# A change to a kernel

A Trainium2 kernel in raw Bass. Each change is traced through the code before it is run; then its result is given, and at the end why.

## The inputs

From the reference program:

~~~python
D_MODEL = 2048
BATCH = 1
SEQ = 256
DEPTH = 1
CHUNK = 64
D_MIX = D_MODEL
D_MLSTM = D_MIX // 2
MLSTM_HEADS = 4
MLSTM_HEAD_DIM = D_MLSTM // MLSTM_HEADS
D_LRU = D_MIX - D_MLSTM
LRU_BLOCKS = 8
LRU_BLOCK_DIM = D_LRU // LRU_BLOCKS
LRU_CONV = 4
LRU_C = 8.0
D_FF = 5632
FFN_CONV = 3
EPS = 1e-6
PROJ_COLS = 4 * D_MLSTM + 2 * MLSTM_HEADS + 2 * D_LRU
kernel_name = "hymba_mlstm_rglru_convffn"
_drawn_inputs = setup_inputs
def setup_inputs(seed: int = 0) -> dict:
    key = jax.random.key(seed)
    ks = jax.random.split(key, 24)
    f32 = jnp.float32
    def nrm(k, shape, scale):
        return jax.random.normal(k, shape, f32) * scale
    x = jax.random.normal(ks[0], (BATCH, SEQ, D_MODEL), f32)
    norm_mix_g = 1.0 + nrm(ks[1], (DEPTH, D_MODEL), 0.02)
    w_in = nrm(ks[2], (DEPTH, D_MODEL, PROJ_COLS), D_MODEL ** -0.5)
    i_bias = nrm(ks[3], (DEPTH, MLSTM_HEADS), 0.1)
    f_bias = jnp.linspace(3.0, 6.0, MLSTM_HEADS, dtype=f32)[None, :] + nrm(ks[4], (DEPTH, MLSTM_HEADS), 0.1)
    b_gate_m = jnp.concatenate([i_bias, f_bias], axis=-1)
    mlstm_norm_g = 1.0 + nrm(ks[5], (DEPTH, MLSTM_HEADS, MLSTM_HEAD_DIM), 0.02)
    lru_conv_w = nrm(ks[6], (DEPTH, LRU_CONV, D_LRU), LRU_CONV ** -0.5)
    lru_conv_b = nrm(ks[7], (DEPTH, D_LRU), 0.01)
    lru_wa = nrm(ks[8], (DEPTH, LRU_BLOCKS, LRU_BLOCK_DIM, LRU_BLOCK_DIM), LRU_BLOCK_DIM ** -0.5)
    lru_ba = nrm(ks[9], (DEPTH, D_LRU), 0.01)
    lru_wx = nrm(ks[10], (DEPTH, LRU_BLOCKS, LRU_BLOCK_DIM, LRU_BLOCK_DIM), LRU_BLOCK_DIM ** -0.5)
    lru_bx = nrm(ks[11], (DEPTH, D_LRU), 0.01)
    u = jax.random.uniform(ks[12], (DEPTH, D_LRU), f32, 0.9, 0.999)
    a_base = u ** (1.0 / LRU_C)
    lru_lambda = jnp.log(a_base) - jnp.log1p(-a_base)
    w_out = nrm(ks[13], (DEPTH, D_MIX, D_MODEL), D_MIX ** -0.5)
    norm_ffn_g = 1.0 + nrm(ks[14], (DEPTH, D_MODEL), 0.02)
    w_up = nrm(ks[15], (DEPTH, D_MODEL, 2 * D_FF), D_MODEL ** -0.5)
    ffn_conv_w = nrm(ks[16], (DEPTH, FFN_CONV, D_FF), FFN_CONV ** -0.5)
    ffn_conv_b = nrm(ks[17], (DEPTH, D_FF), 0.01)
    w_down = nrm(ks[18], (DEPTH, D_FF, D_MODEL), D_FF ** -0.5)
    norm_final_g = 1.0 + nrm(ks[19], (D_MODEL,), 0.02)
    return {"x": x, "norm_mix_g": norm_mix_g, "w_in": w_in, "b_gate_m": b_gate_m,
            "mlstm_norm_g": mlstm_norm_g, "lru_conv_w": lru_conv_w, "lru_conv_b": lru_conv_b,
            "lru_wa": lru_wa, "lru_ba": lru_ba, "lru_wx": lru_wx, "lru_bx": lru_bx,
            "lru_lambda": lru_lambda, "w_out": w_out, "norm_ffn_g": norm_ffn_g, "w_up": w_up,
            "ffn_conv_w": ffn_conv_w, "ffn_conv_b": ffn_conv_b, "w_down": w_down,
            "norm_final_g": norm_final_g}
def setup_inputs(seed=0):
    import zlib
    import numpy as np
    out = dict(_drawn_inputs(seed))
    spreads = {}
    factors = {'norm_mix_g': 3.001,
     'mlstm_norm_g': 18.877,
     'lru_conv_b': 3.18,
     'lru_ba': 39.115,
     'lru_bx': 29.799,
     'norm_ffn_g': 3.978,
     'ffn_conv_b': 24.074,
     'norm_final_g': 8.469}
    for name, (base, spread) in spreads.items():
        noise = np.random.default_rng([zlib.crc32(name.encode()), seed]).standard_normal(out[name].shape)
        drawn = base * np.exp(spread * noise) if base else spread * noise
        out[name] = __import__('jax').numpy.asarray(drawn.astype(out[name].dtype))
    for name, factor in factors.items():
        out[name] = (out[name] * factor).astype(out[name].dtype)
    return out
~~~

## The kernel

This version passes the check below. Parts that the changes do not touch are left out, as marked.

~~~python
from contextlib import ExitStack
import concourse.bass as bass
from concourse import mybir
F32 = mybir.dt.float32
F32R = mybir.dt.float32r
ALU = mybir.AluOpType
ACT = mybir.ActivationFunctionType
P = 128
D = 2048
S = 256
KT = D // P
ROWS = S // P
H = 4
# ... lines 14 to 18 left out
D_FF = 5632
FT = D_FF // P
# ... lines 21 to 23 left out
RING = 4
CH = 4
COLS = 256
HALF = CH * COLS
BANK = 512
MIX_GROUPS = 6
OUT_BODIES = KT // RING
UP_ITERS = D_FF // COLS
DOWN_BODIES = FT // RING
G_MIX = 0
G_OUT = G_MIX + H * MIX_GROUPS
G_UP = G_OUT + 2 * OUT_BODIES
G_DOWN = G_UP + 2 * UP_ITERS
G_END = G_DOWN + 2 * DOWN_BODIES
NOT_BANKED = 2 * OUT_BODIES
# ... lines 39 to 46 left out
PAR_GATE = PAR_FFN + FT * FFN_PAR
NPAR = PAR_GATE + 1
F_ROW = 32
# ... lines 50 to 55 stand in the diff
    def __init__(self, sem, base, names):
        self.sem, self.base, self.names = sem, base, names.split()
        self.n = len(self.names)
    def after(self, name, i=0):
# ... lines 60 to 66 stand in the diff
        def sb(name, shape, dt=F32, where=ctx):
            return where.enter_context(nc.sbuf_tensor(name, shape, dt))
        xres = sb("xres", [P, ROWS, D])
        xn = sb("xn", [P, ROWS, D])
# ... lines 71 to 73 left out
        aT = sb("aT", [P, RING, 2, S], F32R)
        par = sb("par", [P, NPAR])
        cst = sb("cst", [P, NCONST])
# ... lines 77 to 83 stand in the diff
        gate_cols = ExitStack()
        gwh = sb("gwh", [P, KT, P], F32R, where=gate_cols)
        gwl = sb("gwl", [P, KT, P], F32R, where=gate_cols)
        gate_cols.close()
        mixer = ExitStack()
        mixT = sb("mixT", [P, KT, S], where=mixer)
# ... lines 90 to 97 stand in the diff
        den = sb("den", [P, S], where=mixer)
        hT = sb("hT", [P, 2, S], where=mixer)
        hsq = sb("hsq", [P, 2, S], where=mixer)
# ... lines 101 to 114 left out
        hg = sb("hg", [P, 2 * H], where=mixer)
        gates = ExitStack()
        grow = sb("grow", [64, S], where=gates)
        gtmp = sb("gtmp", [64, S], where=gates)
        logf = sb("logf", [H, S], where=gates)
        fsum = sb("fsum", [H, S], where=gates)
        gdif = sb("gdif", [H, S], where=gates)
        neg = sb("neg", [H, 2, S], where=gates)
# ... lines 123 to 125 left out
        act = sb("act", [P, FT, S], where=ffn)
        fg = sb("fg", [P, 2, S + FTAPS - 1], where=ffn)
        fc = sb("fc", [P, 2, S], where=ffn)
# ... lines 129 to 134 stand in the diff
        x_landed = [sem(f"x_landed{n}") for n in range(2 * ROWS)]
        par_landed = sem("par_landed")
# ... lines 137 to 142 stand in the diff
        unit_used = sem("unit_used")
        group_free = sem("group_free")
        half_copied = sem("half_copied")
        a_hi_ready = sem("a_hi_ready")
        a_lo_ready = sem("a_lo_ready")
        stored = sem("stored")
# ... lines 149 to 175 stand in the diff
        def after(eng, steps, name, i=0):
            eng.wait_ge(steps.sem, steps.after(name, i))
        def did(ins, steps, name, seen={}):
            key = id(steps)
            assert steps.names[seen.get(key, 0) % steps.n] == name, (name, steps.names[seen.get(key, 0) % steps.n])
            seen[key] = seen.get(key, 0) + 1
            ins.then_inc(steps.sem, 1)
        block = ctx.enter_context(nc.Block())
        @block.sync
        def _(sp):
            xv = x.rearrange("a (r p) (c d) -> (a r) c p d", p=P, c=2)
            for c in range(2):
                for r in range(ROWS):
                    sp.dma_start(xres[:, r, c * HALF:(c + 1) * HALF], xv[r, c]).then_inc(x_landed[c * ROWS + r], 16)
            def load(group, s, src, dst):
                sp.wait_ge(lo_ready, group * RING + s + 1)
                sp.dma_start(dst, src).then_inc(raw_landed[s], 16)
# ... lines 193 to 198 left out
            def load_body(group, weights, b, half):
                rows = weights.rearrange("(b s p) n -> s p b n", s=RING, p=P)
# ... lines 201 to 206 left out
            def load_head(i, last):
                g0 = i * MIX_GROUPS + 2
                for g, col in enumerate((COL_V, COL_O, COL_XR, COL_GR)):
                    load_group(g0 + g, in_v, i * COLS + col)
                    if g == 1:
                        sp.wait_ge(pe_step, E1.after("lru", i - 1))
                        for n, view in enumerate((wa_v, wx_v)):
                            sp.dma_start(lru_w[:, :, n, :], view[bass.ds(i, 1)].rearrange("i k b j -> k (i b) j")).then_inc(lru_w_landed, 16)
# ... lines 215 to 225 left out
            with sp.Fori(0, UP_ITERS) as j:
                for g in range(2):
                    load_group(j * 2 + (G_UP + g), up_v, j * COLS + g * D_FF)
# ... lines 229 to 240 stand in the diff
            def act_fn(out_, in_, fn=ACT.Copy, **kw):
                return sc.activation(out_, in_, fn, **kw)
            def round_units(group, slots=range(RING)):
                for s in slots:
                    act_e.wait_ge(raw_landed[s], group * 16 + 16)
                    act_e.wait_ge(unit_used, group * RING + s + 1)
                    act_fn(w[:, s, :, 0, :], raw[:, s, :].rearrange("p (c n) -> p c n", c=CH)).then_inc(hi_ready, 1)
            def round_tiles(src, first, slots=range(RING)):
                for s in slots:
                    act_fn(aT[:, s, 0, :], src[:, bass.ds(first + s, 1), :].rearrange("p a n -> p (a n)")).then_inc(a_hi_ready, 1)
            def copy_half(group, pair, dst):
                act_e.wait_ge(unit_used, group * RING + 2 * RING)
                act_fn(dst, ps[:, 2 * pair:2 * pair + 2, 0:COLS]).then_inc(half_copied, 1)
            def squares(A, half, landed):
                for r in range(ROWS):
                    landed(r)
                    cols = slice(half * HALF, (half + 1) * HALF)
                    n = SSQ + half * ROWS + r
                    did(act_fn(xn[:, r, cols], xres[:, r, cols], ACT.Square, accum_out=small[:, n:n + 1]), A, f"sq{half}_{r}")
            def warm_sqrt(A):
                did(act_fn(small[:, WARM:WARM + 1], small[:, C_EPS:C_EPS + 1], ACT.Sqrt), A, "warm")
# ... lines 262 to 267 stand in the diff
                    kt = 2 * b + n
                    ins = act_fn(xT[:, kt, 0, :], ps[:, 4 + b % 4, n * S:(n + 1) * S],
                                 scale=par[:, gains + kt:gains + kt + 1])
                did(ins, A, f"t{b}")
            after(act_e, V0, "start")
# ... lines 273 to 280 stand in the diff
                round_units(0, [s])
            act_e.wait_ge(gate_landed, 16)
            did(act_fn(gwh[:], gw), A0, "gw_hi")
# ... lines 284 to 290 left out
            did(act_fn(grow[:], ps[0:64, B_SC, 0:S]), A0, "gate_half")
            after(act_e, V0, "f_abs")
            did(act_fn(gtmp[F_ROW:F_ROW + H], gtmp[F_ROW:F_ROW + H], ACT.Exp), A0, "f_exp")
# ... lines 294 to 308 stand in the diff
                after(act_e, E1, "pv", i)
                did(act_fn(hsq[:].rearrange("p a t -> p (a t)"), ps[:, B_PV, :], ACT.Square), A1, "hsq")
                round_units(g0 + 3)
                copy_half(g0 + 2, 0, xr[:, :, TAPS - 1:])
                after(act_e, V1, "hvar", i)
                did(act_fn(rstd_h[:], rstd_h[:], ACT.Sqrt, bias=small[:, C_TINY:C_TINY + 1]), A1, "rms_std")
# ... lines 315 to 320 stand in the diff
                               bias=lp[:, 0, bass.ds(i * 2 + n, 1)]), A1, f"r_tanh{n}")
                for n in range(2):
                    did(act_fn(ig[:, n, :], ps[:, B_I, n * S:(n + 1) * S], ACT.Tanh, scale=0.5,
                               bias=lp[:, 1, bass.ds(i * 2 + n, 1)]), A1, f"i_tanh{n}")
                after(act_e, A1, "r_tanh1", i)
                for n in range(2):
                    did(act_fn(lruA[:, n, :], rg[:, n, :], ACT.Exp, scale=lp[:, 2, bass.ds(i * 2 + n, 1)],
                               bias=lp[:, 2, bass.ds(i * 2 + n, 1)]), A1, f"lru_a{n}")
                for n in range(2):
# ... lines 330 to 337 stand in the diff
                if not last:
                    round_units(g0 + 5)
                after(act_e, V1, "gq", i)
# ... lines 341 to 348 left out
            def contraction(src, first_group, bodies, A, V):
                for half in range(2):
                    base = first_group + half * bodies + 1
                    if half == 1:
                        for s in range(RING):
                            round_units(base, [s])
                            round_tiles(src, RING, [s])
                        warm_sqrt(A)
                        squares(A, 0, lambda r: after(act_e, V, f"out0_{r}"))
                    with act_e.Fori(half, bodies - 1) as b:
                        for s in range(RING):
                            round_units(b + base, [s])
                            round_tiles(src, b * RING + RING, [s])
                    for s in range(RING):
                        if base + bodies - 1 < G_END:
                            round_units(base + bodies - 1, [s])
                        if half == 0:
                            round_tiles(src, 0, [s])
# ... lines 367 to 373 stand in the diff
                copy_half(group, 0, fg[:, :, FTAPS - 1:])
                after(act_e, V3, "c1_2", j)
                did(act_fn(fs[:], fc[:], ACT.Silu), A3, "silu")
            round_units(G_UP + 1)
            gate_post(G_UP, 0)
            with act_e.Fori(0, UP_ITERS - 1) as j:
                round_units(j * 2 + (G_UP + 2))
                act_e.wait_ge(dve_step, V3.after("act", j - 1))
# ... lines 382 to 389 left out
            contraction(act, G_DOWN, DOWN_BODIES, A4, V4)
            squares(A4, 1, lambda r: after(act_e, V4, f"out1_{r}"))
            std(A4, V4)
# ... lines 393 to 399 stand in the diff
            def split_units(group, slots=range(RING)):
                for s in slots:
                    dve.wait_ge(hi_ready, group * RING + s + 1)
                    v.tensor_tensor(w[:, s, :, 1, :], raw[:, s, :].rearrange("p (c n) -> p c n", c=CH),
                                    w[:, s, :, 0, :], ALU.subtract).then_inc(lo_ready, 1)
            def split_tiles(src, first, count, slots=range(RING)):
                for s in slots:
                    dve.wait_ge(a_hi_ready, count + s + 1)
                    v.tensor_tensor(aT[:, s, 1, :], src[:, bass.ds(first + s, 1), :].rearrange("p a n -> p (a n)"),
                                    aT[:, s, 0, :], ALU.subtract).then_inc(a_lo_ready, 1)
            def add_half(n, pair, dst):
                dve.wait_ge(half_copied, n + 1)
                v.tensor_tensor(dst, ps[:, 2 * pair:2 * pair + 2, COLS:2 * COLS], dst, ALU.add).then_inc(group_free, 1)
            def norm_scale(A, V):
# ... lines 414 to 418 left out
                after(dve, A, "std")
                did(v.reciprocal(small[:, RSTD:RSTD + ROWS], small[:, STD:STD + ROWS]), V, "rstd")
                after(dve, V, "rstd")
# ... lines 422 to 431 stand in the diff
                    kt = 2 * b + n
                    ins = v.scalar_tensor_tensor(out=xT[:, kt, 1, :], in0=ps[:, 4 + b % 4, n * S:(n + 1) * S],
                                                 scalar=par[:, gains + kt:gains + kt + 1], in1=xT[:, kt, 0, :],
                                                 op0=ALU.mult, op1=ALU.subtract)
                did(ins, V, f"t{b}")
            v.memset(small[:], 0.0).then_inc(lo_ready, RING)
            dve.wait_ge(lo_ready, RING)
            v.memset(small[:, C_EPS + 1:C_EPS + 2], 0.0).then_inc(group_free, FREE_AT_START)
            v.memset(ones[:], 1.0)
# ... lines 441 to 447 stand in the diff
                split_units(0, [s])
            after(dve, A0, "gw_hi")
            did(v.tensor_tensor(gwl[:], gw, gwh[:], ALU.subtract), V0, "gw_lo")
# ... lines 451 to 462 left out
            did(v.tensor_scalar(lp[:, 0:2, :], lru_par[:, 5:7, :], 0.5, None, ALU.mult), V0, "half_bias")
            after(dve, V0, "half_bias")
            did(v.tensor_scalar(lp[:, 3, :], lp[:, 3, :], LRU_C / 2, None, ALU.mult), V0, "nc_col")
            did(v.tensor_scalar(hg[:], par[:, PAR_HEAD:PAR_HEAD + 2 * H], 0.5, None, ALU.mult), V0, "hg")
# ... lines 467 to 470 left out
            did(v.tensor_tensor(grow[:], ps[0:64, B_SC, S:2 * S], grow[:], ALU.add), V0, "gate_sum")
            after(dve, V0, "gate_sum")
            did(v.tensor_scalar(grow[:], grow[:], par[0:64, PAR_GATE:PAR_GATE + 1], None, ALU.add), V0, "gate_bias")
            after(dve, V0, "gate_bias")
            did(v.tensor_scalar(gtmp[frow], grow[frow], -1.0, None, ALU.mult), V0, "f_neg")
            after(dve, V0, "f_neg")
            did(v.tensor_tensor(gtmp[frow], gtmp[frow], grow[frow], ALU.min), V0, "f_abs")
# ... lines 478 to 482 left out
            did(v.tensor_tensor_scan(fsum[:], one_row, logf[:], 0.0, ALU.mult, ALU.add), V0, "fsum")
            after(dve, V0, "fsum")
            did(v.tensor_tensor(gdif[:], grow[0:H], fsum[:], ALU.subtract), V0, "gdif")
            after(dve, V0, "gdif")
            did(v.tensor_tensor_scan(logf[:], one_row, gdif[:], 0.0, ALU.mult, ALU.max), V0, "cmax")
            after(dve, V0, "cmax")
            did(v.tensor_scalar(neg[:, 0, :], logf[:], -1.0, None, ALU.mult), V0, "neg_M")
            after(dve, V0, "neg_M")
            did(v.tensor_tensor(neg[:, 1, :], neg[:, 0, :], fsum[:], ALU.subtract), V0, "neg_m")
            after(dve, V0, "neg_m")
            did(v.tensor_scalar(neg[:, 1, :], neg[:, 1, :], FLOOR_LN, None, ALU.min), V0, "neg_clip")
            split_units(2)
            add_half(1, 1, kT[:])
# ... lines 496 to 504 stand in the diff
                g0 = i * MIX_GROUPS + 2
                def lpar(n, k):
# ... lines 507 to 517 stand in the diff
                did(v.scalar_tensor_tensor(out=pT[:], in0=ps[:, B_SC, 0:3 * P], scalar=DH ** -0.5, in1=decay[:],
                                           op0=ALU.mult, op1=ALU.mult), V1, "pT")
                split_units(g0 + 2)
# ... lines 521 to 527 stand in the diff
                chain("den")
                did(v.scalar_tensor_tensor(out=den[:], in0=den[:], scalar=EPS, in1=den[:], op0=ALU.mult, op1=ALU.mult), V1, "dsq")
                split_units(g0 + 3)
# ... lines 531 to 551 left out
                chain("og")
                for n in range(2):
                    did(v.scalar_tensor_tensor(out=mixT[:, bass.ds(i * 2 + n, 1), :].rearrange("p a t -> p (a t)"),
# ... lines 555 to 560 stand in the diff
                did(v.tensor_tensor(lruH[:], lruA[:], lruA[:], ALU.mult), V1, "asq")
                after(dve, A1, "lru_t1", i)
# ... lines 563 to 570 stand in the diff
                for n in range(2):
                    did(v.tensor_tensor_scan(lruH[:, n, :], lruA[:, n, :], lruU[:, n, :], 0.0, ALU.mult, ALU.add),
                        V1, f"scan{n}")
# ... lines 574 to 585 left out
                did(v.scalar_tensor_tensor(out=mixT[:, bass.ds(i * 2 + 2 * H, 2), :], in0=gr2[:], scalar=0.5, in1=lruH[:],
                                           op0=ALU.mult, op1=ALU.mult), V1, "mixl")
                if not last:
# ... lines 589 to 604 stand in the diff
                    if half == 1:
# ... lines 606 to 613 stand in the diff
                            split_tiles(src, b * RING + RING, b * RING + tiles, [s])
                    for s in range(RING):
                        if base + bodies - 1 < G_END:
# ... lines 617 to 625 stand in the diff
            did(v.memset(fg[:, :, 0:FTAPS - 1], 0.0), V2, "fpad")
            after(dve, V2, "fpad")
            def gate_post(n, j):
# ... lines 629 to 647 left out
            n_up = G_UP - NOT_BANKED
            split_units(G_UP + 1)
            gate_post(n_up, 0)
            with dve.Fori(0, UP_ITERS - 1) as j:
                split_units(j * 2 + (G_UP + 2))
                up_post(j * 2 + (n_up + 1), j)
                split_units(j * 2 + (G_UP + 3))
                gate_post(j * 2 + (n_up + 2), j + 1)
            for s in range(RING):
# ... lines 657 to 683 stand in the diff
                did(nc.gpsimd.tensor_tensor(xn[:, r, 0:HALF], xres[:, r, 0:HALF], gfin[:, 0:HALF], ALU.mult), L4, f"xg{r}")
# ... lines 685 to 693 stand in the diff
                    for r in range(ROWS):
                        kt = 2 * b + n
                        ins = nc.tensor.transpose(ps[:, 4 + b % 4, n * S + r * P:n * S + (r + 1) * P],
                                                  xn[:, r, kt * P:(kt + 1) * P], ident)
                        if V is V0 and b == 0 and n == 0 and r == 0:
                            ins.then_inc(unit_used, RING)
                did(ins, E, f"t{b}")
            def unit(g, s, pair, rows_out=False):
                pe.wait_ge(lo_ready, g * RING + (s + 1 + RING))
                for c in range(CH):
                    kt = s * CH + c
                    for n in range(2):
                        full, rest = ps[:, 2 * pair + n, :], ps[:, 2 * pair + n, COLS:2 * COLS]
                        cut = slice(n * P, (n + 1) * P)
                        if rows_out:
                            mm(full, xT[:, kt, 0, cut], w[:, s, c, :, :].rearrange("p a n -> p (a n)"),
                               start=kt == 0, stop=False)
                            ins = mm(rest, xT[:, kt, 1, cut], w[:, s, c, 0, :], start=False, stop=kt == KT - 1)
                        else:
                            mm(full, w[:, s, c, 0, cut], xT[:, kt, :, :].rearrange("p a n -> p (a n)"),
                               start=kt == 0, stop=False)
                            ins = mm(rest, w[:, s, c, 1, cut], xT[:, kt, 0, :], start=False, stop=kt == KT - 1)
                ins.then_inc(unit_used, 1)
            def group(g, n_banked, pair, rows_out=False):
# ... lines 718 to 747 stand in the diff
                pe.wait_ge(group_free, freed(g0 - 1))
                after(pe, V1, "arg1", i)
                pe.wait_ge(act_step, A1.after("i_tanh1", i - 1))
                for n in range(2):
                    mm(ps[:, B_SC, 0:S], kT[:, n, 0:P], qT[:, n, :], start=n == 0, stop=n == 1)
                for n in range(2):
                    ins = mm(ps[:, B_SC, S:S + P], kT[:, n, P:S], qT[:, n, P:S], start=n == 0, stop=n == 1)
# ... lines 755 to 758 left out
                for n in range(2):
                    cut = slice(n * P, (n + 1) * P)
                    mm(ps[:, B_PV, n * S:(n + 1) * S], vN[:, 0, cut], pT[:, 0:S], start=True, stop=False)
                    mm(ps[:, B_PV, n * S + P:(n + 1) * S], vN[:, 1, cut], pT[:, S:S + P], start=False, stop=True)
# ... lines 763 to 773 stand in the diff
                    if s == 2:
                        after(pe, V1, f"conv1_{TAPS - 1}", i)
                        pe.wait_ge(lru_w_landed, i * 32 + 32)
                        for bank, k in ((B_R, 0), (B_I, 1)):
                            for n in range(2):
                                ins = mm(ps[:, bank, n * S:(n + 1) * S], lru_w[:, n, k, :], xc[:, n, :], start=True, stop=True)
                        did(ins, E1, "lru")
                if not last:
                    group(g0 + 4, g0 + 4, 0)
                    group(g0 + 5, g0 + 5, 1)
# ... lines 784 to 790 stand in the diff
                        pe.wait_ge(group_free, banked_before + FREE_AT_START)
                    def body(b, first=False, last=False):
                        for s in range(RING):
                            n_unit = b * RING + s
                            pe.wait_ge(lo_ready, n_unit + ((first + half * bodies) * RING + 1 + RING))
                            pe.wait_ge(a_lo_ready, n_unit + (count + half * bodies * RING + 1))
                            for r in range(ROWS):
                                cut = slice(r * P, (r + 1) * P)
                                for a_part, w_part in ((0, 0), (0, 1), (1, 0)):
                                    for n in range(2):
                                        ins = mm(ps[:, bank0 + 2 * r + n, :], aT[:, s, a_part, cut],
# ... lines 802 to 821 stand in the diff
    import concourse.bacc as bacc
    from concourse.bass_utils import run_bass_kernel_spmd
    a = {k: np.asarray(v) for k, v in inputs.items()}
    def cols(v, n):
# ... lines 826 to 832 left out
    par = np.concatenate([cols(a["norm_mix_g"][0], KT), cols(a["norm_ffn_g"][0], KT),
                          cols(a["mlstm_norm_g"][0].reshape(-1), 2 * H),
                          lru.reshape(P, -1), ffn.reshape(P, -1), bias], axis=1)
    gate = np.zeros((P, KT, P), np.float32)
    gate_cols = a["w_in"][0][:, 4 * D_M:4 * D_M + 2 * H].reshape(KT, P, 2 * H).transpose(1, 0, 2)
    gate[:, :, 0:H] = gate_cols[:, :, :H]
    gate[:, :, F_ROW:F_ROW + H] = gate_cols[:, :, H:]
# ... lines 840 to 850 stand in the diff
        in_map[f"{name}_dram"] = np.ascontiguousarray(array)
        args.append(nc.dram_tensor(f"{name}_dram", array.shape, F32, kind="ExternalInput").ap())
# ... lines 853 to 856 left out
~~~

## The check

Each version is built for the chip and then run in the instruction-level simulator with its race detector on. The run must end, and the outputs must be finite and agree with the reference within bounds. A version can fail by a data race, a semaphore race, a deadlock, NaN or inf, wrong values, a read of memory that it has not written, or a refusal by the build. The simulator fills memory that was never written with NaN and refuses most reads of bytes that still belong to an earlier tile.

## Change 1, to the kernel above

~~~diff
--- before.py
+++ after.py
@@ -50,6 +50,7 @@
 C_ID, C_TRI = 0, P
 NCONST = 2 * P
 SSQ, VAR, STD, C_EPS, RSTD, WARM, C_TINY = 0, 4, 6, 8, 10, 12, 13
+WARM_UP = 24
 TINY = 1e-34
 FLOOR_LN = 47.0
 class Steps:
@@ -60,7 +61,7 @@
         return i * self.n + (self.base + self.names.index(name) + 1)
     def end(self, iterations=1):
         return self.base + self.n * iterations
-def hybrid_block(nc, x, w_in, w_out, w_up, w_down, wa, wx, gate_w, par_in, const_in, sel_in, gfin_in, out):
+def hybrid_block(nc, x, w_in, w_out, w_up, w_down, wa, wx, gate_w, par_in, const_in, gfin_in, out):
     with ExitStack() as ctx:
         def sem(name):
             return ctx.enter_context(nc.semaphore(name))
@@ -77,7 +78,6 @@
         gfin = sb("gfin", [P, D])
         small = sb("small", [P, 16])
         ones = sb("ones", [P, P])
-        sel = sb("sel", [H, H, P])
         ident = cst[:, C_ID:C_ID + P]
         tri = cst[:, C_TRI:C_TRI + P]
         gw = gfin[:].rearrange("p (k n) -> p k n", k=KT)
@@ -90,8 +90,7 @@
         qT = sb("qT", [P, 2, S], where=mixer)
         kT = sb("kT", [P, 2, S], where=mixer)
         vN = sb("vN", [P, ROWS, DH], where=mixer)
-        negM = sb("negM", [P, H, S], where=mixer)
-        floor = sb("floor", [P, H, S], where=mixer)
+        bc = sb("bc", [P, H, 2, S], where=mixer)
         gcol = sb("gcol", [P, ROWS, H], where=mixer)
         decay = sb("decay", [P, 3 * P], where=mixer)
         pT = sb("pT", [P, 3 * P], where=mixer)
@@ -129,6 +128,7 @@
         fs = sb("fs", [P, 2, S], where=ffn)
         fu = sb("fu", [P, 2, S], where=ffn)
         ffn.close()
+        rows_dram = nc.dram_tensor("rows", [H, 2 * S], F32, kind="Internal").ap()
         ps = ctx.enter_context(nc.psum_tensor("ps", [P, 8, BANK], F32))
         B_SC, B_R, B_PV, B_DEN = 4, 5, 6, 7
         B_I = B_SC
@@ -137,6 +137,7 @@
         gate_landed = sem("gate_landed")
         gfin_landed = sem("gfin_landed")
         lru_w_landed = sem("lru_w_landed")
+        rows_stored, bc_landed = sem("rows_stored"), sem("bc_landed")
         raw_landed = [sem(f"raw_landed{s}") for s in range(RING)]
         hi_ready = sem("hi_ready")
         lo_ready = sem("lo_ready")
@@ -149,27 +150,29 @@
         act_step, dve_step, pe_step, pool_step = sem("act_step"), sem("dve_step"), sem("pe_step"), sem("pool_step")
         stats_act = "warm sq0_0 sq0_1 sq1_0 sq1_1 std "
         stats_dve = "ssum var rstd "
-        xn_steps = " ".join(f"xn{r}_{c}" for c in range(4) for r in range(ROWS)) + " "
+        xn_steps = "xn0 xn1 xn2 xn3 "
         tr_steps = " ".join(f"t{b}" for b in range(KT // 2)) + " "
+        y_steps = "y0_0 y0_1 y1_0 y1_1"
         out_steps = "out0_0 out0_1 out1_0 out1_1 "
-        A0 = Steps(act_step, 0, stats_act + tr_steps + "gw_hi lam_exp lam_ln gate_half f_exp f_ln floor0 floor1 floor2 floor3")
+        A0 = Steps(act_step, 0, stats_act + xn_steps + tr_steps + "gw_hi lam_exp lam_ln gate_half f_exp f_ln floor")
         V0 = Steps(dve_step, 0, "start " + stats_dve + xn_steps + tr_steps + "gw_lo lam_neg lam_abs lam_relu softplus c_col"
-                   " half_bias nc_col hg gate_sum gate_bias f_neg f_abs logf fsum gdif cmax neg_M neg_m neg_clip gcol0 gcol1"
-                   " negM0 negM1 negM2 negM3 pads")
-        E0 = Steps(pe_step, 0, tr_steps + "gates gcol0 gcol1 bc0 bc1 bc2 bc3")
+                   " half_bias nc_col hg gate_sum gate_bias f_neg f_abs logf fsum gdif cmax neg_M neg_m neg_clip gcol0 gcol1 pads")
+        E0 = Steps(pe_step, 0, tr_steps + "gates gcol0 gcol1")
         A1 = Steps(act_step, A0.end(), "decay hsq rms_std o_tanh r_tanh0 r_tanh1 i_tanh0 i_tanh1 lru_a0 lru_a1 lru_t0 lru_t1 lru_s g_tanh")
         V1 = Steps(dve_step, V0.end(), "arg0 arg1 pT dneg den dsq hvar"
                    " conv0_0 conv1_0 conv0_1 conv1_1 conv0_2 conv1_2 conv0_3 conv1_3 rstd og mix0 mix1"
                    " ux asq w u scan0 scan1 gsq gp gq gh mixl")
         E1 = Steps(pe_step, E0.end(), "scores pv rms lru")
-        L1 = Steps(pool_step, 0, "mask0 mask1")
-        A2 = Steps(act_step, A1.end(H), stats_act + tr_steps)
+        L1 = Steps(pool_step, 0, "mask0 mask1 nsq")
+        EO = Steps(pe_step, E1.end(H), "row0_0 row0_1")
+        A2 = Steps(act_step, A1.end(H), stats_act + xn_steps + tr_steps)
         V2 = Steps(dve_step, V1.end(H), out_steps + stats_dve + xn_steps + tr_steps + "fpad")
-        E2 = Steps(pe_step, E1.end(H), tr_steps)
+        E2 = Steps(pe_step, EO.end(), tr_steps)
         A3 = Steps(act_step, A2.end(), "silu")
         V3 = Steps(dve_step, V2.end(), "c0_0 c1_0 c0_1 c1_1 c0_2 c1_2 act")
-        A4 = Steps(act_step, A3.end(UP_ITERS), stats_act + "y0 y1")
-        V4 = Steps(dve_step, V3.end(UP_ITERS), out_steps + stats_dve + "y0 y1")
+        ED = Steps(pe_step, E2.end(), "row0_0 row0_1")
+        A4 = Steps(act_step, A3.end(UP_ITERS), stats_act + y_steps)
+        V4 = Steps(dve_step, V3.end(UP_ITERS), out_steps + stats_dve + y_steps)
         L4 = Steps(pool_step, L1.end(H), "xg0 xg1")
         def freed(n):
             return n + (1 + FREE_AT_START)
@@ -229,12 +232,14 @@
             for half in range(2):
                 with sp.Fori(0, DOWN_BODIES) as b:
                     load_body(b + (G_DOWN + half * DOWN_BODIES), w_down, b, half)
-            yv = out.rearrange("a (r p) (c d) -> (a r) c p d", p=P, c=2)
-            for c, steps in ((0, A4), (1, V4)):
-                for r in range(ROWS):
-                    after(sp, steps, f"y{r}")
-                    sp.dma_start(yv[r, c], xn[:, r, c * HALF:(c + 1) * HALF]).then_inc(stored, 16)
-            sp.wait_ge(stored, 16 * ROWS * 2)
+            yv = out.rearrange("a (r p) (c d) -> (a r) c p d", p=P, d=BANK)
+            for r in range(ROWS):
+                for n in range(2):
+                    for half, steps in ((0, A4), (1, V4)):
+                        after(sp, steps, f"y{r}_{n}")
+                        c = half * 2 + n
+                        sp.dma_start(yv[r, c], xn[:, r, c * BANK:(c + 1) * BANK]).then_inc(stored, 16)
+            sp.wait_ge(stored, 16 * ROWS * D // BANK)
         @block.scalar
         def _(act_e):
             sc = nc.scalar
@@ -262,6 +267,12 @@
             def std(A, V):
                 after(act_e, V, "var")
                 did(act_fn(small[:, STD:STD + ROWS], small[:, VAR:VAR + ROWS], ACT.Sqrt), A, "std")
+            def normalise(A, V):
+                std(A, V)
+                after(act_e, V, "rstd")
+                for c in range(4):
+                    cols = slice(c * BANK, (c + 1) * BANK)
+                    did(act_fn(xn[:, 1, cols], xres[:, 1, cols], scale=small[:, RSTD + 1:RSTD + 2]), A, f"xn{c}")
             def transposed_hi(A, E, gains, b):
                 after(act_e, E, f"t{b}")
                 for n in range(2):
@@ -273,8 +284,8 @@
             warm_sqrt(A0)
             for half in range(2):
                 squares(A0, half, lambda r: act_e.wait_ge(x_landed[half * ROWS + r], 16))
-            std(A0, V0)
-            act_e.wait_ge(par_landed, 48)
+            normalise(A0, V0)
+            act_e.wait_ge(par_landed, 32)
             for s in range(RING):
                 transposed_hi(A0, E0, PAR_GMIX, 2 * s)
                 transposed_hi(A0, E0, PAR_GMIX, 2 * s + 1)
@@ -294,15 +305,14 @@
             after(act_e, A0, "f_exp")
             did(act_fn(gtmp[F_ROW:F_ROW + H], gtmp[F_ROW:F_ROW + H], ACT.Ln, bias=1.0), A0, "f_ln")
             round_units(2)
+            after(act_e, V0, "neg_clip")
+            did(act_fn(neg[:, 1, :], neg[:, 1, :], ACT.Exp), A0, "floor")
             copy_half(1, 1, kT[:])
-            for h in range(H):
-                after(act_e, E0, f"bc{h}")
-                did(act_fn(floor[:, h, :], ps[:, 4 + h, S:2 * S], ACT.Exp), A0, f"floor{h}")
             def head(i, last):
                 g0 = i * MIX_GROUPS + 2
+                round_units(g0 + 1)
                 after(act_e, V1, "arg1", i)
                 did(act_fn(decay[:], decay[:], ACT.Exp), A1, "decay")
-                round_units(g0 + 1)
                 copy_half(g0, 0, vN[:])
                 round_units(g0 + 2)
                 copy_half(g0 + 1, 1, oT[:])
@@ -315,6 +325,8 @@
                 act_e.wait_ge(group_free, freed(g0 + 1))
                 did(act_fn(oT[:], oT[:], ACT.Tanh, scale=0.5), A1, "o_tanh")
                 round_units(g0 + 4, range(3))
+                if last:
+                    round_tiles(mixT, 0)
                 after(act_e, E1, "lru", i)
                 for n in range(2):
                     did(act_fn(rg[:, n, :], ps[:, B_R, n * S:(n + 1) * S], ACT.Tanh, scale=0.5,
@@ -330,8 +342,6 @@
                     did(act_fn(lruT[:, n, :], rg[:, n, :], ACT.Tanh, scale=lp[:, 3, bass.ds(i * 2 + n, 1)],
                                bias=lp[:, 3, bass.ds(i * 2 + n, 1)]), A1, f"lru_t{n}")
                 round_units(g0 + 4, range(3, RING))
-                if last:
-                    round_tiles(mixT, 0)
                 after(act_e, V1, "w", i)
                 did(act_fn(lruT[:], lruT[:], ACT.Sqrt, scale=0.25), A1, "lru_s")
                 copy_half(g0 + 3, 1, gr[:])
@@ -367,7 +377,7 @@
             after(act_e, V1, "mixl", H - 1)
             contraction(mixT, G_OUT, OUT_BODIES, A2, V2)
             squares(A2, 1, lambda r: after(act_e, V2, f"out1_{r}"))
-            std(A2, V2)
+            normalise(A2, V2)
             for b in range(KT // 2):
                 transposed_hi(A2, E2, PAR_GFFN, b)
             def gate_post(group, j):
@@ -393,7 +403,9 @@
             after(act_e, V4, "rstd")
             for r in range(ROWS):
                 after(act_e, L4, f"xg{r}")
-                did(act_fn(xn[:, r, 0:HALF], xn[:, r, 0:HALF], scale=small[:, RSTD + r:RSTD + r + 1]), A4, f"y{r}")
+                for n in range(2):
+                    cols = slice(n * BANK, (n + 1) * BANK)
+                    did(act_fn(xn[:, r, cols], xn[:, r, cols], scale=small[:, RSTD + r:RSTD + r + 1]), A4, f"y{r}_{n}")
         @block.vector
         def _(dve):
             v = nc.vector
@@ -422,10 +434,8 @@
             def normalise(A, V):
                 norm_scale(A, V)
                 for c in range(4):
-                    for r in range(ROWS):
-                        cols = slice(c * BANK, (c + 1) * BANK)
-                        did(v.tensor_scalar(xn[:, r, cols], xres[:, r, cols], small[:, RSTD + r:RSTD + r + 1], None, ALU.mult),
-                            V, f"xn{r}_{c}")
+                    cols = slice(c * BANK, (c + 1) * BANK)
+                    did(v.tensor_scalar(xn[:, 0, cols], xres[:, 0, cols], small[:, RSTD:RSTD + 1], None, ALU.mult), V, f"xn{c}")
             def transposed_lo(A, V, gains, b):
                 after(dve, A, f"t{b}")
                 for n in range(2):
@@ -441,7 +451,7 @@
             v.memset(small[:, C_TINY:C_TINY + 1], TINY)
             did(v.memset(small[:, C_EPS:C_EPS + 1], EPS), V0, "start")
             normalise(A0, V0)
-            dve.wait_ge(par_landed, 48)
+            dve.wait_ge(par_landed, 32)
             for s in range(RING):
                 transposed_lo(A0, V0, PAR_GMIX, 2 * s)
                 transposed_lo(A0, V0, PAR_GMIX, 2 * s + 1)
@@ -496,9 +506,6 @@
             for r in range(ROWS):
                 after(dve, E0, f"gcol{r}")
                 did(v.tensor_copy(gcol[:, r, :], ps[:, 5 + r, 0:H]), V0, f"gcol{r}")
-            for h in range(H):
-                after(dve, A0, f"floor{h}")
-                did(v.tensor_copy(negM[:, h, :], ps[:, 4 + h, 0:S]), V0, f"negM{h}")
             did(v.memset(xr[:, :, 0:TAPS - 1], 0.0), V0, "pads")
             after(dve, V0, "pads")
             def head(i, last):
@@ -507,11 +514,10 @@
                     return par[:, bass.ds(i * (2 * LRU_PAR) + (PAR_LRU + n * LRU_PAR + k), 1)]
                 def chain(name):
                     after(dve, V1, name, i)
-                minus_m = negM[:, bass.ds(i, 1), :].rearrange("p a t -> p (a t)")
-                did(v.tensor_scalar(decay[:, 0:S], minus_m, gcol[:, 0, bass.ds(i, 1)], 0.0, ALU.add, ALU.min), V1, "arg0")
-                did(v.tensor_scalar(decay[:, S:S + P], negM[:, bass.ds(i, 1), P:S].rearrange("p a t -> p (a t)"),
+                split_units(g0 + 1)
+                did(v.tensor_scalar(decay[:, 0:S], bc[:, bass.ds(i, 1), 0, :].rearrange("p a t -> p (a t)"), gcol[:, 0, bass.ds(i, 1)], 0.0, ALU.add, ALU.min), V1, "arg0")
+                did(v.tensor_scalar(decay[:, S:S + P], bc[:, bass.ds(i, 1), 0, P:S].rearrange("p a t -> p (a t)"),
                                     gcol[:, 1, bass.ds(i, 1)], 0.0, ALU.add, ALU.min), V1, "arg1")
-                split_units(g0 + 1)
                 add_half(g0, 0, vN[:])
                 after(dve, L1, "mask1", i)
                 after(dve, E1, "scores", i)
@@ -521,7 +527,7 @@
                 add_half(g0 + 1, 1, oT[:])
                 after(dve, E1, "pv", i)
                 did(v.scalar_tensor_tensor(out=den[:], in0=ps[:, B_DEN, 0:S], scalar=-1.0,
-                                           in1=floor[:, bass.ds(i, 1), :].rearrange("p a t -> p (a t)"),
+                                           in1=bc[:, bass.ds(i, 1), 1, :].rearrange("p a t -> p (a t)"),
                                            op0=ALU.mult, op1=ALU.max), V1, "dneg")
                 chain("dneg")
                 did(v.tensor_tensor(den[:], ps[:, B_DEN, 0:S], den[:], ALU.max), V1, "den")
@@ -555,6 +561,8 @@
                                                in0=hT[:, n, :], scalar=hg[:, bass.ds(i * 2 + n, 1)], in1=rstd_h[:],
                                                op0=ALU.mult, op1=ALU.mult), V1, f"mix{n}")
                 split_units(g0 + 4, range(3))
+                if last:
+                    split_tiles(mixT, 0, 0)
                 after(dve, A1, "i_tanh1", i)
                 did(v.scalar_tensor_tensor(out=lruU[:], in0=ig[:], scalar=1.0, in1=xc[:], op0=ALU.add, op1=ALU.mult), V1, "ux")
                 after(dve, A1, "lru_a1", i)
@@ -563,8 +571,6 @@
                 chain("asq")
                 did(v.scalar_tensor_tensor(out=lruT[:], in0=lruH[:], scalar=1.0, in1=lruT[:], op0=ALU.add, op1=ALU.mult), V1, "w")
                 split_units(g0 + 4, range(3, RING))
-                if last:
-                    split_tiles(mixT, 0, 0)
                 after(dve, A1, "lru_s", i)
                 did(v.tensor_tensor(lruU[:], lruU[:], lruT[:], ALU.mult), V1, "u")
                 chain("u")
@@ -589,16 +595,21 @@
                     add_half(g0 + 4, 0, qT[:])
                     split_units(g0 + 6)
                     add_half(g0 + 5, 1, kT[:])
+            dve.wait_ge(bc_landed, 16 * H)
             with dve.Fori(0, H - 1) as i:
                 head(i, False)
             head(H - 1, True)
-            def add_residual(V, half):
+            def add_residual(V, E, half, used):
                 for r in range(ROWS):
+                    if r == 0:
+                        after(dve, E, f"row0_{half}")
+                    else:
+                        dve.wait_ge(unit_used, used)
                     cols = slice(half * HALF, (half + 1) * HALF)
                     bank = 4 * (1 - half) + 2 * r
                     did(v.tensor_tensor(xres[:, r, cols], ps[:, bank:bank + 2, :].rearrange("p a n -> p (a n)"),
                                         xres[:, r, cols], ALU.add), V, f"out{half}_{r}")
-            def contraction(src, first_group, bodies, count, V):
+            def contraction(src, first_group, bodies, count, V, E):
                 for half in range(2):
                     base = first_group + half * bodies + 1
                     tiles = count + half * bodies * RING + RING
@@ -606,8 +617,7 @@
                         for s in range(RING):
                             split_units(base, [s])
                             split_tiles(src, RING, tiles, [s])
-                        dve.wait_ge(unit_used, base * RING)
-                        add_residual(V, 0)
+                        add_residual(V, E, 0, base * RING)
                     with dve.Fori(half, bodies - 1) as b:
                         for s in range(RING):
                             split_units(b + base, [s])
@@ -617,9 +627,8 @@
                             split_units(base + bodies - 1, [s])
                         if half == 0:
                             split_tiles(src, 0, tiles + (bodies - 1) * RING, [s])
-                dve.wait_ge(unit_used, (first_group + 2 * bodies) * RING + RING)
-                add_residual(V, 1)
-            contraction(mixT, G_OUT, OUT_BODIES, 0, V2)
+                add_residual(V, E, 1, (first_group + 2 * bodies) * RING + RING)
+            contraction(mixT, G_OUT, OUT_BODIES, 0, V2, EO)
             normalise(A2, V2)
             for b in range(KT // 2):
                 transposed_lo(A2, V2, PAR_GFFN, b)
@@ -657,27 +666,34 @@
                 split_units(G_DOWN, [s])
                 split_tiles(act, 0, 2 * KT, [s])
             up_post(n_up + 2 * UP_ITERS - 1, UP_ITERS - 1)
-            contraction(act, G_DOWN, DOWN_BODIES, 2 * KT, V4)
+            contraction(act, G_DOWN, DOWN_BODIES, 2 * KT, V4, ED)
             dve.wait_ge(gfin_landed, 16)
             norm_scale(A4, V4)
             for r in range(ROWS):
-                cols = slice(HALF, 2 * HALF)
-                did(v.scalar_tensor_tensor(out=xn[:, r, cols], in0=xres[:, r, cols], scalar=small[:, RSTD + r:RSTD + r + 1],
-                                           in1=gfin[:, cols], op0=ALU.mult, op1=ALU.mult), V4, f"y{r}")
+                for n in range(2):
+                    cols = slice(HALF + n * BANK, HALF + (n + 1) * BANK)
+                    did(v.scalar_tensor_tensor(out=xn[:, r, cols], in0=xres[:, r, cols], scalar=small[:, RSTD + r:RSTD + r + 1],
+                                               in1=gfin[:, cols], op0=ALU.mult, op1=ALU.mult), V4, f"y{r}_{n}")
         @block.gpsimd
         def _(pool):
             pool.dma_start(cst[:], const_in).then_inc(par_landed, 16)
             pool.dma_start(par[:], par_in).then_inc(par_landed, 16)
-            pool.dma_start(sel[:], sel_in).then_inc(par_landed, 16)
             pool.wait_ge(x_landed[2 * ROWS - 1], 16)
             pool.dma_start(gw, gate_w.rearrange("p (k n) -> p k n", k=KT)).then_inc(gate_landed, 16)
-            after(pool, V0, "gw_lo")
-            pool.dma_start(gfin[:], gfin_in.to_broadcast([P, D])).then_inc(gfin_landed, 16)
-            pool.wait_ge(par_landed, 48)
+            pool.wait_ge(par_landed, 32)
+            after(pool, A0, "floor")
+            pool.dma_start(rows_dram, neg[:].rearrange("h a t -> h (a t)")).then_inc(rows_stored, 16)
+            pool.wait_ge(rows_stored, 16)
+            for h in range(H):
+                pool.dma_start(bc[:, h].rearrange("p a t -> p (a t)"), rows_dram[h:h + 1].to_broadcast([P, 2 * S])).then_inc(bc_landed, 16)
             with pool.Fori(0, H) as i:
                 after(pool, A1, "decay", i)
                 for n, col in enumerate((0, S)):
                     did(nc.gpsimd.tensor_tensor(decay[:, col:col + P], decay[:, col:col + P], tri, ALU.mult), L1, f"mask{n}")
+                after(pool, A1, "hsq", i)
+                did(nc.gpsimd.tensor_tensor(hsq[:, 0, :], hsq[:, 0, :], hsq[:, 1, :], ALU.add), L1, "nsq")
+            after(pool, V0, "gw_lo")
+            pool.dma_start(gfin[:], gfin_in.to_broadcast([P, D])).then_inc(gfin_landed, 16)
             pool.wait_ge(gfin_landed, 16)
             for r in range(ROWS):
                 after(pool, A4, f"sq0_{r}")
@@ -685,9 +701,9 @@
         @block.tensor
         def _(pe):
             mm = nc.tensor.matmul
-            def transpose_bank(V, E, b):
-                for r in range(ROWS):
-                    after(pe, V, f"xn{r}_{b // 2}")
+            def transpose_bank(A, V, E, b):
+                after(pe, V, f"xn{b // 2}")
+                after(pe, A, f"xn{b // 2}")
                 if b >= 4:
                     after(pe, V, f"t{b - 4}")
                 for n in range(2):
@@ -718,30 +734,30 @@
                 pe.wait_ge(group_free, n_banked + 1)
                 for s in range(RING):
                     unit(g, s, pair, rows_out)
-            def first_group(V, E, g, n_banked):
+            def first_group(A, V, E, g, n_banked):
                 for b in range(4):
-                    transpose_bank(V, E, b)
+                    transpose_bank(A, V, E, b)
                 pe.wait_ge(group_free, n_banked + 1)
                 for s in range(RING):
                     after(pe, V, f"t{2 * s + 1}")
                     unit(g, s, 0)
                     if s < 2:
-                        transpose_bank(V, E, 2 * s + 4)
-                        transpose_bank(V, E, 2 * s + 5)
-            pe.wait_ge(par_landed, 48)
-            first_group(V0, E0, 0, 0)
+                        transpose_bank(A, V, E, 2 * s + 4)
+                        transpose_bank(A, V, E, 2 * s + 5)
+            after(pe, V0, "start")
+            for _ in range(WARM_UP):
+                mm(ps[:, B_DEN, 0:P], ones[:], ones[:], start=True, stop=True)
+            pe.wait_ge(par_landed, 32)
+            first_group(A0, V0, E0, 0, 0)
             after(pe, V0, "gw_lo")
             for kt in range(KT):
                 mm(ps[:, B_SC, :], gwh[:, kt, :], xT[:, kt, :, :].rearrange("p a n -> p (a n)"), start=kt == 0, stop=False)
                 ins = mm(ps[:, B_SC, S:2 * S], gwl[:, kt, :], xT[:, kt, 0, :], start=False, stop=kt == KT - 1)
             did(ins, E0, "gates")
             group(1, 1, 1)
-            after(pe, V0, "neg_clip")
+            after(pe, V0, "gdif")
             for r in range(ROWS):
                 did(nc.tensor.transpose(ps[:, 5 + r, 0:H], gdif[:, r * P:(r + 1) * P], cst[0:H, C_ID:C_ID + H]), E0, f"gcol{r}")
-            after(pe, V0, "gcol1")
-            for h in range(H):
-                did(mm(ps[:, 4 + h, :], sel[:, h, :], neg[:].rearrange("p a t -> p (a t)"), start=True, stop=True), E0, f"bc{h}")
             def head(i, last):
                 g0 = i * MIX_GROUPS + 2
                 group(g0, g0, 0, rows_out=True)
@@ -763,11 +779,9 @@
                 mm(ps[:, B_DEN, 0:S], ones[:], pT[:, 0:S], start=True, stop=False)
                 did(mm(ps[:, B_DEN, P:S], ones[:], pT[:, S:S + P], start=False, stop=True), E1, "pv")
                 group(g0 + 2, g0 + 2, 0)
-                after(pe, A1, "hsq", i)
+                after(pe, L1, "nsq", i)
                 after(pe, V1, "den", i)
-                for n in range(2):
-                    ins = mm(ps[:, B_DEN, S:2 * S], ones[:], hsq[:, n, :], start=n == 0, stop=n == 1)
-                did(ins, E1, "rms")
+                did(mm(ps[:, B_DEN, S:2 * S], ones[:], hsq[:, 0, :], start=True, stop=True), E1, "rms")
                 pe.wait_ge(group_free, g0 + (3 + 1))
                 for s in range(RING):
                     unit(g0 + 3, s, 1)
@@ -784,7 +798,7 @@
             with pe.Fori(0, H - 1) as i:
                 head(i, False)
             head(H - 1, True)
-            def contraction(first, bodies, count, banked_before):
+            def contraction(first, bodies, count, banked_before, E):
                 for half in range(2):
                     bank0 = 4 * (1 - half)
                     if half == 1:
@@ -802,20 +816,22 @@
                                                  w[:, s, 2 * n:2 * n + 2, w_part, :],
                                                  start=first and s == 0 and a_part == 0 and w_part == 0,
                                                  stop=last and s == RING - 1 and a_part == 1)
+                                if last and s == RING - 1 and r == 0:
+                                    did(ins, E, f"row0_{half}")
                             ins.then_inc(unit_used, 1)
                     body(0, first=True)
                     with pe.Fori(1, bodies - 1) as b:
                         body(b)
                     body(bodies - 1, last=True)
             after(pe, A1, "i_tanh1", H - 1)
-            contraction(G_OUT, OUT_BODIES, 0, G_OUT)
+            contraction(G_OUT, OUT_BODIES, 0, G_OUT, EO)
             n_up = G_UP - NOT_BANKED
-            first_group(V2, E2, G_UP, n_up)
+            first_group(A2, V2, E2, G_UP, n_up)
             with pe.Fori(0, UP_ITERS - 1) as j:
                 group(j * 2 + (G_UP + 1), j * 2 + (n_up + 1), 1)
                 group(j * 2 + (G_UP + 2), j * 2 + (n_up + 2), 0)
             group(G_DOWN - 1, n_up + 2 * UP_ITERS - 1, 1)
-            contraction(G_DOWN, DOWN_BODIES, 2 * KT, G_DOWN - NOT_BANKED)
+            contraction(G_DOWN, DOWN_BODIES, 2 * KT, G_DOWN - NOT_BANKED, ED)
 _WEIGHTS = ["w_in", "w_out", "w_up", "w_down"]
 def kernel(**inputs):
     import numpy as np
@@ -840,11 +856,8 @@
     const = np.zeros((P, NCONST), np.float32)
     const[:, C_ID:C_ID + P] = np.eye(P)
     const[:, C_TRI:C_TRI + P] = np.triu(np.ones((P, P)))
-    sel = np.zeros((H, H, P), np.float32)
-    for h in range(H):
-        sel[h, h] = 1.0
     arrays = {"x": a["x"], **{n: a[n][0] for n in _WEIGHTS}, "wa": a["lru_wa"][0], "wx": a["lru_wx"][0],
-              "gate_w": gate.reshape(P, -1), "par": par, "const": const, "sel": sel, "gfin": a["norm_final_g"].reshape(1, D)}
+              "gate_w": gate.reshape(P, -1), "par": par, "const": const, "gfin": a["norm_final_g"].reshape(1, D)}
     nc = bacc.Bacc("TRN2", target_bir_lowering=False, num_devices=1)
     in_map, args = {}, []
     for name, array in arrays.items():
~~~

### Trace

1. Hunks in diff order.
 - `WARM_UP = 24`; `sel`/`sel_in` removed; `negM` and `floor` become `bc` [P,H,2,S]; new DRAM tensor `rows`; new semaphores `rows_stored`, `bc_landed`.
 - Step lists: `xn0..xn3` on both ACT and DVE, `floor`, `nsq`, `EO`, `ED`, `y{r}_{n}`.
 - Sync: stores in eight 512-column pieces.
 - ACT: `normalise` does row 1 of `xn`; `floor` in place on `neg`; `round_units(g0 + 1)` before `decay`; `round_tiles(mixT, 0)` earlier; split `y`.
 - DVE: row 0 of `xn`; `negM` copies gone; `split_units(g0 + 1)` before `arg0`; `split_tiles(mixT, 0, 0)` earlier; `bc_landed` wait; per-row residual waits; split `y`.
 - Pool: row store, four broadcasts, `nsq`, later `gfin` load.
 - PE: warm-up in bank 7, two waits per transpose bank, `gdif` wait, no `bc{h}` matmuls, one `rms` matmul, `row0_{half}`.
 - Host: `sel` array removed.

2. Do the step lists match the `did` order? ACT A0: `warm`, four `sq`, `std`, `xn0..3`, `t0..t7`, ..., `f_ln`, `floor`. `normalise` runs `std` then `xn`, before `transposed_hi`; `floor` follows `f_ln`. DVE V0 ends `gcol0 gcol1 pads`, as coded. V2 is `out`, stats, `xn`, `t`, `fpad`. A4 and V4 loop r then n, giving `y0_0 y0_1 y1_0 y1_1`. EO sits at `E1.end(H)`, E2 at `EO.end()`, ED at `E2.end()`; PE takes no steps in the up phase. L1 has 3 names, so L4 starts at 12. All consistent.

3. Does `par_landed` reach 32? Two DMAs of 16 remain, and every printed wait (ACT, DVE, Pool, PE) says 32. It waits for the full total, so an intermediate count cannot pass it.

4. Warm-up: `mm(ps[:, B_DEN, 0:P], ones[:], ones[:], start=True, stop=True)` after `start`. Is `ones` written? `v.memset(ones[:], 1.0)` precedes the memset that carries `start` on DVE, and the Trainium skill describes that queue as strict FIFO. The output is 128 columns of bank 7. The next writer there is the transpose for b=3, also on PE, whose matmuls complete in program order. No other engine reads bank 7 before `t3`.

5. Split normalise. DVE writes `xn[:, 0]`, ACT writes `xn[:, 1]`. Both regions held the Square outputs; `rstd` comes after `std`, which follows all squares on ACT. ACT's scale is `small[:, RSTD + 1]`, behind `after(act_e, V, "rstd")`. PE waits on both `xn{b // 2}` steps: b=0,1 read columns 0–511, b=7 reads 1536–2047, matching chunk 3. For A2, `xres` row 1 is complete because `rstd` follows both `out` halves. Cycle? ACT `std` waits `var`, DVE waits `std`, ACT then waits `rstd`: no loop.

6. Broadcast path. Who writes `neg`? DVE writes `neg_M` and `neg_clip`; ACT waits `neg_clip`, then exponentiates slot 1; Pool waits `floor`. The store moves [4, 512] into `rows`, and `pool.wait_ge(rows_stored, 16)` orders the reads, as the skill requires of a DMA reading what an earlier one wrote. Four broadcasts of [128, 512] fill `bc[:, h]`, and DVE waits `16 * H` = 64, the total. PE no longer reads `neg`. Slot 0 replaces `negM`, slot 1 replaces `floor`; the exponent's argument is the same clipped row, at most 47, so it stays finite.

7. Does `bc` share live bytes? `gwh` and `gwl` take 8 KiB each, and `mixT`, the first mixer tensor, takes 16 KiB. Besides, `floor` follows `gate_half`, which consumes the product of those weights. `bc` is 8 KiB, as the two old buffers were; `sel` frees 2 KiB. The close calls for `gates` are in unprinted lines.

8. Could the `floor` move block ACT? `round_units(2)` needs PE group 1, which PE issues before its `gdif` wait. `neg_clip` needs `f_ln`, earlier on ACT. DVE's `add_half(1, 1, kT[:])` comes after `neg_clip`. No cycle. The `gcol` transposes use banks 5 and 6, whose transposed data was consumed long before `gdif`; `gdif` is not rewritten.

9. Head order with i=0, g0=2: ACT rounds group 3, each slot waiting `unit_used` 13..16, that is, PE's group 2. PE runs group 2 before waiting on `arg1`, and its low parts come from `split_units(2)`. DVE then splits group 3 and issues `arg0`, `arg1`. For i=1, g0=8, `split_units(g0 + 6)` of the previous head feeds PE before that head's last add. For i=3, g0=20, the same pattern. No circular wait.

10. `nsq`: Pool adds two SBUF halves in place after `hsq`; PSUM is not involved. PE waits `pool_step` ≥ 3i+3: 3, 6, 12 for i=0, 1, 3. DVE waits `mask1` at 3i+2. Could the next `hsq` overwrite early? It waits `pv` of i+1, which PE issues after `rms` of i. The ones matmul over the sum equals the two accumulated ones. `den` is still awaited before bank 7 is written.

11. Early tiles: `round_tiles(mixT, 0)` reads tiles 0–3, the mLSTM tiles of heads 0 and 1. At i=3 ACT has passed `hvar` of head 3. `aT` has no earlier printed user. Could PE now enter banks 4–7 too soon? It waits `i_tanh1` of head 3 for banks 4 and 5, and `a_lo_ready` now follows `mix1`, after the reads of banks 6 and 7. DVE's split waits on ACT's rounding, which precedes ACT's `lru` wait. Tiles 4 onward still wait for `mixl`.

12. Residual: `row0_{half}` rides on the last r=0 matmul of the last body. Half 0: DVE reads banks 4,5 while PE may write 6,7; half 1: 0,1 against 2,3. Separate banks, no collision by the skill's rule. Row 1 waits the former `unit_used` value. The `row0` increment comes before that unit's `unit_used`, so it adds no dependence.

13. Tail. `gfin` loads after the Pool loop, and `gw_lo` is past, so the aliased `gw` is dead. DVE and Pool wait `gfin_landed`. Stores: 8 DMAs, 128 = `16 * ROWS * D // BANK`; column c = half*2+n matches both writers.

14. The riskiest access is DVE's read of `bc`, closed by `dve.wait_ge(bc_landed, 16 * H)` behind the `rows_stored` wait. The early row-0 read of PSUM closes by bank separation. No fault remains on the printed lines; the forecast is a pass.

Verdict before the run: it passes the check (chance of passing: 86 in 100).

### Result

The version failed with a data race.

~~~text
RaceCondition: Single-core race (core 0)
READ(w) without proper synchronization with prior op WRITE(w) which is Activation instruction #214, but this READ is only synchronized with Activation instructions through #209.
Prior Instruction I-1089 : ACT Activation wait:S[unit_used]>=100 out=[dt.float32r@w_set+6144:[[8192, 128], [512, 4], [1, 256]]] in=[dt.float32@raw_set+3072:[[4096, 128], [1, 1024]], 0, 1, 0] func=ActivationFunctionType.Copy  update:S[hi_ready]++1
Current Instruction I-4065 :  PE Matmult wait:S[a_lo_ready]>=4 out=[dt.float32@ps_set+2048:[[4096, 128], [1, 512]]] in=[dt.float32r@w_set+6144:[[8192, 128], [512, 2], [1, 256]], dt.float32r@aT_set+1536:[[2048, 128], [1, 128]]] start_tensor_calc=False stop_tensor_calc=False tile_size=(128, 128) tile_position=(0, 0) 
  Fi
~~~

## Trying a fix

The message says PE's matmul, waiting `a_lo_ready` at 4, reads slot 3 of `w` (offset 6144) unordered with ACT's write, which waits `unit_used` at 100: group 24, `G_OUT`. PE's order reaches ACT only through #209; the write is #214. The message is cut at "Fi". In `body`, the flag `first` hides `contraction`'s `first`, so slot 3 waits `lo_ready` at 3 + 4 + 1 + 4 = 12 instead of 104. Formerly `a_lo_ready` hid this, since DVE split every `w` slot before `split_tiles`. The change moved `split_tiles(mixT, 0, 0)` ahead of `split_units(g0 + 4, range(3, RING))`. PE needs the true group's count. Renaming the outer parameter supplies it for both halves and both contractions, and keeps the early tiles; moving slot 3 back would leave the wrong wait.

~~~diff
--- before.py
+++ after.py
@@ -799,5 +799,5 @@
                 head(i, False)
             head(H - 1, True)
-            def contraction(first, bodies, count, banked_before, E):
+            def contraction(g0, bodies, count, banked_before, E):
                 for half in range(2):
                     bank0 = 4 * (1 - half)
@@ -807,5 +807,5 @@
                         for s in range(RING):
                             n_unit = b * RING + s
-                            pe.wait_ge(lo_ready, n_unit + ((first + half * bodies) * RING + 1 + RING))
+                            pe.wait_ge(lo_ready, n_unit + ((g0 + half * bodies) * RING + 1 + RING))
                             pe.wait_ge(a_lo_ready, n_unit + (count + half * bodies * RING + 1))
                             for r in range(ROWS):
~~~

Slot 3 of `G_OUT` now waits `lo_ready` at 104, reached only after DVE's split, which follows ACT's write through `hi_ready`. The higher counts could deadlock, but DVE splits each group before PE needs it, and slot 3's rounding needs only `unit_used` 100, from group 23. The last wait equals `G_END * RING + RING`, the total. The `start=first` flags still use the boolean. A second fault hidden behind this race remains the main doubt. Chance of passing: 85 in 100.

The patched version passed the check.

The pass confirms that the higher `lo_ready` counts close the race without a deadlock in the check; the patched version was not run on a chip. The patch cures the fault and gives up no part of the change, and no other printed place needs mending. The forecast's "needs only `unit_used` 100" is false: `round_units` also waits on `raw_landed[s]`, and ACT's earlier work comes first. The rounding of group `G_DOWN` is on no printed line, so for that contraction only the pass shows that the higher count does not deadlock.

## Why change 1 failed

The deciding rule is Python scoping: a parameter of an inner function hides the outer one of the same name, and a bool counts as 1 or 0 in a sum. Before the change, only the `a_lo_ready` wait, together with the issue order on ACT and DVE, protected the read of slot 3 of `w`. A chip could be harmed: the Trainium skill's overview says that engines run in parallel and order only through semaphores, so PE can take old or half-written weights (not run).

The trace in hindsight. Step 11 went wrong. It examined the move of `round_tiles(mixT, 0)` and `split_tiles(mixT, 0, 0)`, but asked only about `mixT`, `aT`, the banks and a circular wait: "`a_lo_ready` now follows `mix1`, after the reads of banks 6 and 7". It never asked what the same matmul's other operand, `w[:, s, 2 * n:2 * n + 2, w_part, :]`, depended on.

The printed lines allowed the test: work out the `lo_ready` wait for s=3 of the first body after head 3, and compare it with the count that `unit` would use for the same group. The parameter `first=False` stands a few lines above that wait.

Step 12 looked into the same `body` for `row0_{half}` without evaluating its waits. Step 5 misstates one range, without effect on the result: with `kt = 2 * b + n`, b=7 reads columns 1792–2047, and it is b=6 and b=7 together that read 1536–2047. Step 14's "No fault remains" falls with step 11; the patched version mends the wait that both passed over.

To carry over. When a change moves a producer ahead of another on the same engine, evaluate numerically every wait of the consumer that reads both, resolving each name in its scope; a wait that looks right may be met long before, with the old issue order doing its work.
